# Attention: splitting the read-out of the transposed probabilities by PSUM bank, with its semaphores on ACT, DVE and PE

A Trainium2 kernel in raw Bass, reviewed for correctness before it was run.

## The reference

~~~python
import jax, jax.numpy as jnp
from jax import lax
import numpy as np
D_MODEL = 1024
BATCH = 1
SEQ = 512
DEPTH = 2
CTX_LEN = 256
GRID_W = 64
HEAD_DIM = 64
A_HEADS = 6
A_KV_HEADS = 2
B_HEADS = 6
B_KV_HEADS = 2
C_GROUPS = 4
C_GROUP_DIM = 64
A_Q = A_HEADS * HEAD_DIM
A_KV = A_KV_HEADS * HEAD_DIM
B_Q = B_HEADS * HEAD_DIM
B_KV = B_KV_HEADS * HEAD_DIM
C_WIDTH = C_GROUPS * C_GROUP_DIM
MIX_WIDTH = A_Q + B_Q + C_WIDTH
D_IN = A_Q + 2 * A_KV + B_Q + 2 * B_KV + C_WIDTH
WINDOW = 128
BLOCK = 128
D_FF = 2816
ROPE_THETA = 10000.0
NORM_EPS = 1e-6
N_MOD = 9
NEG_INF = -1e30
kernel_name = "hybrid_window_axial_fourier_macaron_dit"
def rms_norm(x, g):
    xf = x.astype(jnp.float32)
    y = xf * lax.rsqrt(jnp.mean(xf * xf, axis=-1, keepdims=True) + NORM_EPS)
    return (y * g.astype(jnp.float32)).astype(x.dtype)
def modulate(x, shift, scale):
    return x * (1 + scale) + shift
def swiglu(x, w_gate, w_up, w_down):
    return (jax.nn.silu(x @ w_gate) * (x @ w_up)) @ w_down
def axial_rope_angles(length):
    t = jnp.arange(length)
    row = (t // GRID_W).astype(jnp.float32)
    col = (t % GRID_W).astype(jnp.float32)
    half = HEAD_DIM // 2
    inv = ROPE_THETA ** (-jnp.arange(0, half, 2, dtype=jnp.float32) / half)
    return row[:, None] * inv, col[:, None] * inv
def _rotate_half(x, ang):
    n2 = x.shape[-1] // 2
    cos = jnp.cos(ang)[:, None, :]
    sin = jnp.sin(ang)[:, None, :]
    x1, x2 = x[..., :n2], x[..., n2:]
    return jnp.concatenate([x1 * cos - x2 * sin, x2 * cos + x1 * sin], axis=-1)
def apply_axial_rope(x, ang_row, ang_col):
    xf = x.astype(jnp.float32)
    half = HEAD_DIM // 2
    out = jnp.concatenate([_rotate_half(xf[..., :half], ang_row),
                           _rotate_half(xf[..., half:], ang_col)], axis=-1)
    return out.astype(x.dtype)
def split_mixer_inputs(u):
    bn, length = u.shape[:2]
    sizes = (A_Q, A_KV, A_KV, B_Q, B_KV, B_KV, C_WIDTH)
    idx = [int(i) for i in np.cumsum(sizes)[:-1]]
    qa, ka, va, qb, kb, vb, uf = jnp.split(u, idx, axis=-1)
    heads = lambda t: t.reshape(bn, length, -1, HEAD_DIM)
    return heads(qa), heads(ka), heads(va), heads(qb), heads(kb), heads(vb), uf
def window_attention_latent(q, k, v, k_ctx, v_ctx, sink):
    bn, length = q.shape[:2]
    nb = length // BLOCK
    g = A_HEADS // A_KV_HEADS
    span = BLOCK + 2 * WINDOW
    scale = HEAD_DIM ** -0.5
    qb = q.reshape(bn, nb, BLOCK, A_KV_HEADS, g, HEAD_DIM)
    pad = ((0, 0), (WINDOW, WINDOW), (0, 0), (0, 0))
    kp, vp = jnp.pad(k, pad), jnp.pad(v, pad)
    def band(t):
        return jnp.concatenate(
            [t[:, s:s + length].reshape(bn, nb, BLOCK, A_KV_HEADS, HEAD_DIM) for s in (0, BLOCK, 2 * BLOCK)],
            axis=2)
    kb, vb = band(kp), band(vp)
    s_band = jnp.einsum('bnqkgd,bnskd->bnkgqs', qb, kb, preferred_element_type=jnp.float32) * scale
    s_ctx = jnp.einsum('bnqkgd,bskd->bnkgqs', qb, k_ctx, preferred_element_type=jnp.float32) * scale
    qpos = jnp.arange(nb)[:, None, None] * BLOCK + jnp.arange(BLOCK)[None, :, None]
    kpos = jnp.arange(nb)[:, None, None] * BLOCK - WINDOW + jnp.arange(span)[None, None, :]
    valid = (jnp.abs(kpos - qpos) <= WINDOW) & (kpos >= 0) & (kpos < length)
    s_band = jnp.where(valid[None, :, None, None], s_band, NEG_INF)
    sink_l = jnp.broadcast_to(sink.astype(jnp.float32).reshape(1, 1, A_KV_HEADS, g, 1, 1),
                              s_band.shape[:-1] + (1,))
    p = jax.nn.softmax(jnp.concatenate([s_band, s_ctx, sink_l], axis=-1), axis=-1)
    lc = k_ctx.shape[1]
    p_band = p[..., :span].astype(v.dtype)
    p_ctx = p[..., span:span + lc].astype(v.dtype)
    o = (jnp.einsum('bnkgqs,bnskd->bnqkgd', p_band, vb)
         + jnp.einsum('bnkgqs,bskd->bnqkgd', p_ctx, v_ctx))
    return o.reshape(bn, length, A_Q)
def global_attention_latent(q, k, v, k_ctx, v_ctx):
    bn, length = q.shape[:2]
    nb = length // BLOCK
    g = B_HEADS // B_KV_HEADS
    scale = HEAD_DIM ** -0.5
    qb = q.reshape(bn, nb, BLOCK, B_KV_HEADS, g, HEAD_DIM).transpose(1, 0, 2, 3, 4, 5)
    def one_block(qblk):
        s_lat = jnp.einsum('bqkgd,bskd->bkgqs', qblk, k, preferred_element_type=jnp.float32) * scale
        s_ctx = jnp.einsum('bqkgd,bskd->bkgqs', qblk, k_ctx, preferred_element_type=jnp.float32) * scale
        p = jax.nn.softmax(jnp.concatenate([s_lat, s_ctx], axis=-1), axis=-1).astype(v.dtype)
        return (jnp.einsum('bkgqs,bskd->bqkgd', p[..., :length], v)
                + jnp.einsum('bkgqs,bskd->bqkgd', p[..., length:], v_ctx))
    o = lax.map(one_block, qb)
    return o.transpose(1, 0, 2, 3, 4, 5).reshape(bn, length, B_Q)
def ctx_attention(q, k, v, sink=None):
    bn, lc, hq, _ = q.shape
    hk = k.shape[2]
    g = hq // hk
    qg = q.reshape(bn, lc, hk, g, HEAD_DIM)
    s = jnp.einsum('bqkgd,bskd->bkgqs', qg, k, preferred_element_type=jnp.float32) * (HEAD_DIM ** -0.5)
    if sink is not None:
        sink_l = jnp.broadcast_to(sink.astype(jnp.float32).reshape(1, hk, g, 1, 1), s.shape[:-1] + (1,))
        s = jnp.concatenate([s, sink_l], axis=-1)
    p = jax.nn.softmax(s, axis=-1)[..., :lc].astype(v.dtype)
    o = jnp.einsum('bkgqs,bskd->bqkgd', p, v)
    return o.reshape(bn, lc, hq * HEAD_DIM)
def fourier_mix(u, w_four):
    bn, length = u.shape[:2]
    ug = u.astype(jnp.float32).reshape(bn, length, C_GROUPS, C_GROUP_DIM)
    f = jnp.fft.fft2(ug, axes=(1, 3), norm='ortho').real.astype(u.dtype)
    return jnp.einsum('blgc,gcd->blgd', f, w_four).reshape(bn, length, C_WIDTH)
def trunk_layer(h, hc, c, c_ctx, p, ang_row, ang_col, update_ctx):
    mod = (jax.nn.silu(c) @ p['w_ada'] + p['b_ada'])[:, None, :]
    mod_c = jax.nn.silu(c_ctx) @ p['w_ada'] + p['b_ada']
    s1, sc1, g1, s2, sc2, g2, s3, sc3, g3 = jnp.split(mod, N_MOD, axis=-1)
    s1c, sc1c, g1c, s2c, sc2c, g2c, s3c, sc3c, g3c = jnp.split(mod_c, N_MOD, axis=-1)
    h = h + 0.5 * g1 * swiglu(modulate(rms_norm(h, p['g_ffn1']), s1, sc1), p['w1_gate'], p['w1_up'], p['w1_down'])
    hc = hc + 0.5 * g1c * swiglu(modulate(rms_norm(hc, p['g_ffn1']), s1c, sc1c), p['w1_gate'], p['w1_up'], p['w1_down'])
    qa, ka, va, qb, kb, vb, uf = split_mixer_inputs(modulate(rms_norm(h, p['g_mix']), s2, sc2) @ p['w_in'])
    qa_c, ka_c, va_c, qb_c, kb_c, vb_c, uf_c = split_mixer_inputs(
        modulate(rms_norm(hc, p['g_mix']), s2c, sc2c) @ p['w_in'])
    qb, kb = rms_norm(qb, p['g_qn']), rms_norm(kb, p['g_kn'])
    qb_c, kb_c = rms_norm(qb_c, p['g_qn']), rms_norm(kb_c, p['g_kn'])
    qa, ka = apply_axial_rope(qa, ang_row, ang_col), apply_axial_rope(ka, ang_row, ang_col)
    qb, kb = apply_axial_rope(qb, ang_row, ang_col), apply_axial_rope(kb, ang_row, ang_col)
    o = jnp.concatenate([
        window_attention_latent(qa, ka, va, ka_c, va_c, p['sink']),
        global_attention_latent(qb, kb, vb, kb_c, vb_c),
        fourier_mix(uf, p['w_four']),
    ], axis=-1) @ p['w_out']
    h = h + g2 * o
    h = h + 0.5 * g3 * swiglu(modulate(rms_norm(h, p['g_ffn2']), s3, sc3), p['w2_gate'], p['w2_up'], p['w2_down'])
    if update_ctx:
        oc = jnp.concatenate([
            ctx_attention(qa_c, ka_c, va_c, p['sink']),
            ctx_attention(qb_c, kb_c, vb_c),
            fourier_mix(uf_c, p['w_four']),
        ], axis=-1) @ p['w_out']
        hc = hc + g2c * oc
        hc = hc + 0.5 * g3c * swiglu(modulate(rms_norm(hc, p['g_ffn2']), s3c, sc3c),
                                     p['w2_gate'], p['w2_up'], p['w2_down'])
    return h, hc
def setup_inputs(seed: int = 0) -> dict:
    key = jax.random.key(seed)
    ks = jax.random.split(key, 24)
    f32 = jnp.float32
    nrm = lambda k, shape, s: jax.random.normal(k, shape, f32) * s
    gain = lambda k, shape: 1.0 + 0.02 * jax.random.normal(k, shape, f32)
    D, L = DEPTH, D_MODEL
    return {
        'x': nrm(ks[0], (BATCH, SEQ, D_MODEL), 1.0),
        'c': nrm(ks[1], (BATCH, D_MODEL), 1.0),
        'ctx': nrm(ks[2], (BATCH, CTX_LEN, D_MODEL), 1.0),
        'c_ctx': nrm(ks[3], (D_MODEL,), 1.0),
        'w_ada': nrm(ks[4], (D, L, N_MOD * L), 0.5 * L ** -0.5),
        'b_ada': nrm(ks[5], (D, N_MOD * L), 0.01),
        'g_ffn1': gain(ks[6], (D, L)),
        'g_mix': gain(ks[7], (D, L)),
        'g_ffn2': gain(ks[8], (D, L)),
        'w_in': nrm(ks[9], (D, L, D_IN), L ** -0.5),
        'g_qn': gain(ks[10], (D, HEAD_DIM)),
        'g_kn': gain(ks[11], (D, HEAD_DIM)),
        'sink': nrm(ks[12], (D, A_HEADS), 0.5),
        'w_four': nrm(ks[13], (D, C_GROUPS, C_GROUP_DIM, C_GROUP_DIM), C_GROUP_DIM ** -0.5),
        'w_out': nrm(ks[14], (D, MIX_WIDTH, L), MIX_WIDTH ** -0.5),
        'w1_gate': nrm(ks[15], (D, L, D_FF), L ** -0.5),
        'w1_up': nrm(ks[16], (D, L, D_FF), L ** -0.5),
        'w1_down': nrm(ks[17], (D, D_FF, L), D_FF ** -0.5),
        'w2_gate': nrm(ks[18], (D, L, D_FF), L ** -0.5),
        'w2_up': nrm(ks[19], (D, L, D_FF), L ** -0.5),
        'w2_down': nrm(ks[20], (D, D_FF, L), D_FF ** -0.5),
        'g_final': gain(ks[21], (L,)),
    }
def reference(x, c, ctx, c_ctx, w_ada, b_ada, g_ffn1, g_mix, g_ffn2, w_in, g_qn, g_kn, sink, w_four,
              w_out, w1_gate, w1_up, w1_down, w2_gate, w2_up, w2_down, g_final):
    length = x.shape[1]
    ang_row, ang_col = axial_rope_angles(length)
    h, hc = x, ctx
    for l in range(DEPTH):
        p = {
            'w_ada': w_ada[l], 'b_ada': b_ada[l], 'g_ffn1': g_ffn1[l], 'g_mix': g_mix[l], 'g_ffn2': g_ffn2[l],
            'w_in': w_in[l], 'g_qn': g_qn[l], 'g_kn': g_kn[l], 'sink': sink[l], 'w_four': w_four[l],
            'w_out': w_out[l], 'w1_gate': w1_gate[l], 'w1_up': w1_up[l], 'w1_down': w1_down[l],
            'w2_gate': w2_gate[l], 'w2_up': w2_up[l], 'w2_down': w2_down[l],
        }
        h, hc = trunk_layer(h, hc, c, c_ctx, p, ang_row, ang_col, update_ctx=(l < DEPTH - 1))
    return rms_norm(h, g_final)
_drawn_inputs = setup_inputs
def setup_inputs(seed=0):
    import zlib
    import numpy as np
    out = dict(_drawn_inputs(seed))
    spreads = {}
    factors = {'ctx': 2.857,
     'b_ada': 5.073,
     'g_ffn1': 8.0,
     'g_mix': 8.0,
     'g_ffn2': 8.0,
     'g_qn': 8.0,
     'g_kn': 8.0,
     'sink': 8.0,
     'g_final': 2.748}
    for name, (base, spread) in spreads.items():
        noise = np.random.default_rng([zlib.crc32(name.encode()), seed]).standard_normal(out[name].shape)
        drawn = base * np.exp(spread * noise) if base else spread * noise
        out[name] = __import__('jax').numpy.asarray(drawn.astype(out[name].dtype))
    for name, factor in factors.items():
        out[name] = (out[name] * factor).astype(out[name].dtype)
    return out
~~~

## The kernel before

This version passed the check below.

Parts that the change does not touch are left out, as marked.

~~~python
from contextlib import ExitStack
import numpy as np
import concourse.bass as bass
from concourse import mybir
F32 = mybir.dt.float32
F32R = mybir.dt.float32r
BF16 = mybir.dt.bfloat16
ALU = mybir.AluOpType
ACT = mybir.ActivationFunctionType
AX = mybir.AxisListType
P = 128
D_MODEL, SEQ, CTX, DEPTH, D_FF = 1024, 512, 256, 2, 2816
GRID_W, HD, N_MOD = 64, 64, 9
NORM_EPS, NEG_INF, ROPE_THETA = 1e-6, -1e30, 10000.0
TOK = SEQ + CTX
KD = D_MODEL // P
NF = D_FF // P
BOUNDS = (0, 5, 9, 13, 17, 22)
GROUPS = len(BOUNDS) - 1
ROOM = 5
PLAIN = 2
W_IN_TILES, W_OUT_TILES = 12, 8
PIECE = 4 * P
WHOLE_TILE = ((0, 4), (4, 8))
PIECES, RAWS, AHEAD = 5, 7, 4
SCALE = float(HD) ** -0.5
ADA_COLS = 384
FIRST_UNITS = 4
UC = ADA_COLS // P
FIRST_TILES = FIRST_UNITS * UC
EARLY = 2 * KD - FIRST_TILES
HALF = KD // 2
MODC = N_MOD * KD
MOD_TILES = DEPTH * MODC
KB, QB, KA, QA, VA, VB, UF = 0, (1, 2, 3), 4, (5, 6, 7), 8, 9, (10, 11)
ROPED = 8
P_RING, LAG = 4, 3
# ... lines 38 to 43 left out
X_STEPS = 2 * KD
# ... lines 45 to 129 left out
            for unit in self.stages[n]["units"]:
                if nxt < end and unit[0] >= (PLAIN + 2 if len(unit) == 1 else 0) and unit[0] < (NF - 1 if len(unit) == 1 else GROUPS - 1):
                    self.ada[(n, *unit)] = nxt
                    nxt += 1
            assert nxt == end
        self.first_ada = {n: min(i for key, i in self.ada.items() if key[0] == n) for n in (0, 2, 3)}
        self.ada_before = {}
        for (n, *unit), i in self.ada.items():
            if (i + 2) in [v for key, v in self.ada.items() if key[0] == n]:
                s = self.stages[n]
                split = s["pair"][unit[0]] + 7 if len(unit) == 1 else s["down"][tuple(unit)] + len(self.parts(unit[0])) + AHEAD
                r = min(r for r in range(RAWS, len(self.raws)) if self.raws[r - RAWS][1] > split)
                self.ada_before.setdefault(r, []).append(i + 2)
    @staticmethod
    def parts(g):
        return [(0, 4)] if BOUNDS[g + 1] - BOUNDS[g] == 4 else [(0, 3), (3, 5)]
def score_tiles(layer):
    blocks = 6 if layer < DEPTH - 1 else 4
    return [(b, kv, q, g) for b in range(2) for kv in range(2) for q in range(blocks) for g in range(3)]
def turned_from(i, nb):
    return (i % 2) * (3 * SEQ - nb * P)
def key_blocks(branch, q):
    if q >= 4:
        return []
    return list(range(max(0, q - 1), min(3, q + 1) + 1)) if branch == 0 else [0, 1, 2, 3]
def build(nc, x_t, ctx_t, c_cols, c_rows, w_first, w_turned, b_ada, gains, g_final, qk_gain, sink, w_in, w_four, w_out,
          w_gu, w_down, rope, dft_chan, dft_lat, dft_ctx, out):
    plan = Plan()
    stages = plan.stages
    ctx = ExitStack()
    with ctx:
        sem_of = {}
        def sem(name):
            sem_of[name] = ctx.enter_context(nc.semaphore(name))
            return sem_of[name]
        at = [nc.sbuf_base + 31 & ~31]
        def sb(name, shape, dt=F32, offset=None):
            size = int(np.prod(shape[1:])) * (2 if dt == BF16 else 4)
            if offset is None:
                offset = at[0]
                at[0] += size + 31 & ~31
            return nc.alloc_sbuf_tensor_at(name, shape, dt, offset=offset)
        h = sb("h", [P, KD, TOK])
# ... lines 173 to 255 left out
        scratch = nc.dram_tensor("qk_parts", [8, 2, P, TOK], F32).ap()
        ring = [ctx.enter_context(nc.psum_tensor(f"ring{i}", [P, 1024], F32)) for i in range(2)]
        row = ctx.enter_context(nc.psum_tensor("row", [P, 2048], F32))
        side = row[:, 0:1024]
        bank = [row[:, 1536:2048], row[:, 1024:1536]]
        cond_wide = row[:].rearrange("p (c n) -> p c n", c=2)
        const_loaded, more_loaded = sem("const_loaded"), sem("more_loaded")
        x_loaded, ctx_loaded = [sem(f"x_loaded{i}") for i in range(HALF)], sem("ctx_loaded")
# ... lines 264 to 281 left out
        resid_done, sq_done, acc_done, ssq_ready = sem("resid_done"), sem("sq_done"), sem("acc_done"), sem("ssq_ready")
        std_done, inv_done, vec_ready = sem("std_done"), sem("inv_done"), sem("vec_ready")
        part_done, part_resid = sem("part_done"), sem("part_resid")
        rwide = [sem("rwide_first"), sem("rwide_second")]
        rstd_spread = [sem("rstd_spread_first"), sem("rstd_spread_second")]
        t1_ready, mod_done, x_ready = sem("t1_ready"), sem("mod_done"), sem("x_ready")
        pos_loaded = sem("pos_loaded")
        tab_loaded, wf_zeroed, wf_loaded = sem("tab_loaded"), sem("wf_zeroed"), sem("wf_loaded")
        evac_done, four_mm, four_ready = sem("evac_done"), sem("four_mm"), sem("four_ready")
        v_turned, vhi_done, v_ready = sem("v_turned"), sem("vhi_done"), sem("v_ready")
        f1_done, v1_even, v1_odd = sem("f1_done"), sem("v1_even"), sem("v1_odd")
        f2_done, fodd_done, fsum_done = sem("f2_done"), sem("fodd_done"), sem("fsum_done")
        bn_done, bstd_done, brstd_done, unorm_done = sem("bn_done"), sem("bstd_done"), sem("brstd_done"), sem("unorm_done")
        bwide_done, head_spread = sem("bwide_done"), sem("head_spread")
        sqh_done, rot_done, rope_done, qhi_done, qlo_done = sem("sqh_done"), sem("rot_done"), sem("rope_done"), sem("qhi_done"), sem("qlo_done")
        stored = [sem("stored_even"), sem("stored_odd")]
        stack_loaded = [sem("stack_loaded_even"), sem("stack_loaded_odd")]
        sc_done, nm_ready, exp_done = sem("sc_done"), sem("nm_ready"), sem("exp_done")
        inv_ready = sem("inv_ready")
        scaled_dve, scaled_pool = sem("scaled_dve"), sem("scaled_pool")
        p_turned, pth_done, pt_ready, pv_done = sem("p_turned"), sem("pth_done"), sem("pt_ready"), sem("pv_done")
        corr_done, osum_done, ohi_done, olo_done = sem("corr_done"), sem("osum_done"), sem("ohi_done"), sem("olo_done")
        fhi_done, flo_done = sem("fhi_done"), sem("flo_done")
        out_ready, out_stored = sem("out_ready"), sem("out_stored")
        CONSTS = 11
        def scaled(si):
            k, g = divmod(si, 3)
            return (scaled_dve, k + 1) if g == 0 else (scaled_pool, 2 * k + g)
        def fourier_banks(c):
            return (row[:, 0:512], row[:, 512:1024]) if c == 0 else (row[:, 1024:1536], bank[0])
        def slot_free(eng, s, r):
            name, value = s["release"][r]
            eng.wait_ge(sem_of[name], value)
        FFN_INDEX = {s["n"]: i for i, s in enumerate([s for s in stages if s["kind"] != "mix"])}
        def at_of(i):
            return i - max(b for b in BOUNDS if b <= i)
        def pair_ring(i):
            first = max(PLAIN, max(b for b in BOUNDS if b <= i))
            return ((0 if i < BOUNDS[1] else 1) + i - first) % 2
        def down_ring(g, d):
            return (1 - pair_ring(BOUNDS[g + 1] - 1) + d) % 2
        def pair_banks(i, w2):
            return ring[pair_ring(i)][:, 0:w2], ring[0][:, 512:512 + w2], ring[1][:, 512:512 + w2]
        def weights(q, a, b):
            kind, i, at = plan.slot[q][0:3]
            pair = {"ring": (whi, wlo), "ffn": late_ffn, "mix": late_mix}[kind]
            return [w[:, i, at + a:at + b] for w in pair]
        def late_at(s):
            return (1, 3, 4) if s["kind"] == "mix" else (1, 2, 3, 4)
        def square_count(s, d, p):
            return s["squares"] + d + 1 + (KD - s["whole"] if p == 1 and d >= s["whole"] else 0)
        def sum_count(s, d, p):
            return s["sums"] + d + 1 + (KD - 1 - s["whole"] if p == 1 and d >= s["whole"] else 0)
        def even_odd(a):
            return a.rearrange("p (b e q) -> p b e q", e=2, q=P)
        def t_parts(s):
            parts = [(t1_lat[:], 0, 0, SEQ)]
            return parts + [(t1_ctx[:], 1, SEQ, TOK)] if s["width"] == TOK else parts
        def out_done(s, d):
            if s["kind"] == "mix":
                return s["tile"][W_IN_TILES + d] + 2
            return s["down"][GROUPS - 1, d] + len(plan.parts(GROUPS - 1))
        def out_ring(s, d):
            return (len(s["tiles"]) + d) % 2 if s["kind"] == "mix" else down_ring(GROUPS - 1, d)
        def previous_sums(k):
            x, i = divmod(k - 1, NF - PLAIN)
            return [s for s in stages if s["kind"] != "mix"][x]["pair"][PLAIN + i]
        def t_before(n):
            return sum(len(t_parts(s)) for s in stages[:n] if s["kind"] != "mix")
        def out_counts(layer):
            before = sum(len(score_tiles(l)) // 3 for l in range(layer))
            per = len(score_tiles(layer)) // 6
            return before + per, before + 2 * per
        block = ctx.enter_context(nc.Block())
        @block.sync
        def _(sp):
            sp.dma_start(cond[:], c_cols).then_inc(const_loaded, 16)
            sp.dma_start(bias_ada[:], b_ada).then_inc(const_loaded, 16)
            def source(kind, *at):
                if kind == "gu":
                    w, f, u, half = at
                    return w_gu[w, f, u][:, half * PIECE:(half + 1) * PIECE]
                if kind == "down":
                    w, d, a, b = at
                    return w_down[w, d][:, a * P:b * P]
                layer, j, half = at
                return (w_in if kind == "in" else w_out)[layer, j][:, half * PIECE:(half + 1) * PIECE]
            def load_w(first, count=1):
                for r in range(first, first + count):
                    for i in plan.ada_before.get(r, ()):
                        load_ada(i)
# ... lines 373 to 466 left out
        def pool_ffn(pool, s, sum_squares):
            n = s["n"]
            loaded = lambda r: pool.wait_ge(w_loaded[r % RAWS], 16 * (r // RAWS + 1))
            def sums(i):
# ... lines 471 to 479 left out
                if k > 0:
                    pool.wait_ge(wlo_ready, previous_sums(k) + 3)
                pool.tensor_tensor(s_two[:], s_one[:], raw[:, a11 % RAWS], ALU.subtract).then_inc(s_done, 1)
                pool.tensor_tensor(raw[:, a21 % RAWS], raw[:, a11 % RAWS], raw[:, a21 % RAWS], ALU.subtract).then_inc(s_done, 1)
                return k, q, a11, a12
            def last_sum(k, q, a11, a12):
                loaded(a12)
                pool.wait_ge(s_done, 4 * k + 3)
                pool.wait_ge(wlo_ready, q + 1)
                pool.tensor_tensor(raw[:, a11 % RAWS], raw[:, a12 % RAWS], s_two[:], ALU.subtract).then_inc(s_done, 1)
            pool.wait_ge(x_ready, X_STEPS * (n + 1))
            last_sum(*sums(PLAIN))
# ... lines 492 to 505 left out
        def _(pool):
# ... lines 507 to 542 left out
            for s in stages:
                layer, n, ow = s["layer"], s["n"], s["out_width"]
                if s["kind"] == "mix":
# ... lines 546 to 558 left out
                    def split_out(k, issued):
# ... lines 560 to 569 left out
                        pool.tensor_tensor(xl[here, 3 * b:3 * b + 3, cols], o,
                                           xh[here, 3 * b:3 * b + 3, cols].bitcast(F32), ALU.subtract).then_inc(olo_done, 1)
                    for i, (b, kv, q, g) in enumerate(s["tiles"]):
                        if g == 0:
                            continue
                        si = s["scores"] + i
                        lo = SEQ - P * len(key_blocks(b, q))
                        pool.wait_ge(inv_ready, si + 1)
                        pool.tensor_scalar(prob[:, i % P_RING, lo:TOK], prob[:, i % P_RING, lo:TOK], row_inv[:, i % 8:i % 8 + 1], None,
                                           ALU.mult).then_inc(scaled_pool, 1)
# ... lines 580 to 588 left out
        def act_w_in(act, s, split_hi):
# ... lines 590 to 592 left out
            def round_qk(q):
                width = w_in_width(layer, q)
                act.wait_ge(rope_done, 2 * (q0 + q) + 2)
                if q0 + q >= 2:
                    act.wait_ge(stored[q % 2], 32 * ((q0 + q) // 2))
                act.activation(qkh[:, q % 2, 0:width], roped[:, q % 2, 0:width], ACT.Copy).then_inc(qhi_done, 1)
            def head_std(j):
                n_ = 2 * w_in_width(layer, j) // P
# ... lines 601 to 611 left out
            for j in range(W_IN_TILES):
# ... lines 613 to 615 left out
                if j == 6:
                    act.wait_ge(four_mm, layer + 1)
                    act.activation(four[:].rearrange("p c n -> p (c n)"), bank[0][:, 0:4 * P], ACT.Copy).then_inc(four_ready, 1)
                if j == UF[1]:
                    round_values(0)
# ... lines 621 to 623 left out
                if j in UF:
                    act.activation(uf[:, j % 2, 0:width], ring[j % 2][:, 0:width], ACT.Copy).then_inc(evac_done, 1)
                else:
                    last = act.activation(un[:, j % 2, 0:width], ring[j % 2][:, 0:width], ACT.Copy, scale=SCALE if j in QA else 1.0)
# ... lines 628 to 637 left out
        def act_fourier(act, layer, between):
            for blk in (0, 2, 4):
                act.wait_ge(f1_done, 6 * layer + blk + 1)
                act.activation(v1[:, blk].rearrange("p c n -> p (c n)"), bank[0][:, 0:4 * P], ACT.Copy).then_inc(v1_even, 1)
            for c in range(2):
                wd = w_in_width(layer, UF[0])
# ... lines 644 to 646 left out
                act.wait_ge(f2_done, 2 * layer + c + 1)
                act.activation(fodd[:, c, 0:wo], odd[:, 0:wo], ACT.Copy).then_inc(fodd_done, 1)
                if c == 0:
                    round_fourier(act, layer, 0)
        def round_fourier(act, layer, c):
            wd = w_in_width(layer, UF[0])
            act.wait_ge(fsum_done, 2 * layer + c + 1)
            act.activation(xh[:, 6 + c, 0:wd], fsum[:, c, 0:wd], ACT.Copy).then_inc(fhi_done, 1)
        def act_ffn(act, s, split_hi, add_shift, widen_rows, square_after):
            n, layer, width, p0 = s["n"], s["layer"], s["width"], s["pairs"]
# ... lines 657 to 666 left out
            def round_product(i):
                act.wait_ge(prod_done, p0 + i + 1)
                act.activation(act_hi[:, at_of(i), 0:width], c1[:, 0:width], ACT.Copy).then_inc(ahi_done, 1)
            def round_turned(x):
                parts = t_parts(s)
                for p, (t1, c, a, b) in enumerate(parts):
# ... lines 673 to 680 left out
                    if x != 2:
                        act.activation(dst, src, ACT.Copy).then_inc(thi_done, 1)
                    else:
                        act.wait_ge(step_ready, FFN_INDEX[n] + 1)
# ... lines 685 to 705 left out
            for unit in s["units"][PLAIN:]:
# ... lines 707 to 723 left out
                if k > 0:
                    act.wait_ge(comb_done, 3 * k)
                act.activation(m1[:, 0:w2], a_bank, ACT.Copy).then_inc(copy_done, 1)
                if open_pair is not None:
                    round_product(open_pair)
                open_pair = i
                ahead(q + 1)
                act.wait_ge(piece_used, q + 2)
                act.activation(m5[:, 0:w2], c_bank, ACT.Copy).then_inc(copy_done, 1)
                ahead(q + 2)
                act.wait_ge(piece_used, q + 3)
                act.activation(u2[:, 0:w2], a_bank, ACT.Copy).then_inc(copy_done, 1)
                if i == PLAIN:
                    round_turned(3)
# ... lines 738 to 746 left out
        def _(act):
            def split_hi(first, count=1):
                for q in range(first, first + count):
# ... lines 750 to 761 left out
                    src = raw[:, r % RAWS] if r is not None else (s_one if sums % 4 == 1 else s_two)[:]
                    act.activation(weights(q, 0, cols)[0], src[:, 0:cols], ACT.Copy).then_inc(whi_ready, 1)
            def square(s, d, p, a, b):
                if d >= 2:
# ... lines 766 to 839 left out
            def read_row(u):
                act.wait_ge(ada_row_mm, u + 1)
                if u >= 2:
                    act.wait_ge(first_turned, u - 1)
                act.activation(ada_rows[:, u % 2], ring[0][0:2, u % 2 * SEQ:u % 2 * SEQ + ADA_COLS], ACT.Copy).then_inc(ada_row_read, 1)
            read_row(0)
            read_row(1)
# ... lines 847 to 857 left out
            for l in range(DEPTH):
                last = act.activation(qkg[:, 2 * l:2 * l + 1], qkg[:, 2 * l:2 * l + 1], ACT.Copy, scale=SCALE)
            last.then_inc(qkg_ready, 1)
            norm(0, TOK, 0, 0)
            def square_after(s, d):
                before = s["resid"] + (0 if s["kind"] == "mix" else (GROUPS - 1) * KD)
                if d < s["whole"]:
                    act.wait_ge(resid_done, before + d + 1)
# ... lines 866 to 869 left out
            for s in stages:
                layer, n, width, ow = s["layer"], s["n"], s["width"], s["out_width"]
                if s["kind"] == "mix":
                    act_w_in(act, s, split_hi)
                    tiles = s["tiles"]
                    for i in range(len(tiles) + LAG + 6):
                        if i == 2:
                            act_fourier(act, layer, lambda: split_hi(s["tile"][W_IN_TILES + 1], 2))
                        if i == 4:
                            round_fourier(act, layer, 1)
                        j = i - LAG
                        if 0 <= j < len(tiles):
                            b, kv, q, g = tiles[j]
                            sj, tr = s["scores"] + j, (s["scores"] + j) // 3
                            nb = len(key_blocks(b, q)) + 2
                            act.wait_ge(p_turned, sj + 1)
                            if j == 3:
                                act.wait_ge(flo_done, 2 * layer + 2)
                            if g == 0 and j // 3 >= 2:
                                act.wait_ge(pv_done, tr - 1)
                            c0 = turned_from(j, nb)
                            act.activation(pth[:, j // 3 % 2, 0:nb, g * P:(g + 1) * P],
                                           row[:, c0:c0 + nb * P].rearrange("p (n q) -> p n q", q=P), ACT.Copy).then_inc(pth_done, 1)
                        k = i - LAG - 5
                        if k >= 0 and k % 3 == 0 and k // 3 < len(tiles) // 3:
                            b, kv, q, g = tiles[k]
                            tr = s["scores"] // 3 + k // 3
                            here, there = slice(kv * HD, kv * HD + HD), slice((1 - kv) * HD, (1 - kv) * HD + HD)
                            act.wait_ge(pv_done, tr + 1)
                            act.activation(corr[here, k // 3 % 2], bank[0][there, 0:3 * P], ACT.Copy).then_inc(corr_done, 1)
                        if i < len(tiles):
                            b, kv, q, g = tiles[i]
                            si = s["scores"] + i
                            lo = SEQ - P * len(key_blocks(b, q))
                            act.wait_ge(nm_ready, si + 1)
                            if i == 2:
                                act.wait_ge(f1_done, 6 * (layer + 1))
                            if i >= P_RING:
                                act.wait_ge(p_turned, si - P_RING + 1)
                            lo -= b == 0
                            act.activation(prob[:, i % P_RING, lo:TOK], ring[i % 2][:, lo:TOK], ACT.Exp,
                                           bias=neg_max[:, i % 4:i % 4 + 1],
                                           accum_out=row_sum[:, i % 4:i % 4 + 1]).then_inc(exp_done, 1)
                    act.preload_act_table(ACT.Sqrt)
# ... lines 914 to 920 left out
                if n + 1 < len(stages):
                    nx = stages[n + 1]
                    norm(n + 1, nx["width"], nx["layer"], 1 if nx["kind"] == "mix" else 0, s)
                else:
                    norm(n + 1, SEQ, None, None, s)
        def dve_w_in(dve, s, split_lo):
# ... lines 927 to 953 left out
            def rest_qk(q):
                width = w_in_width(layer, q)
                dve.wait_ge(qhi_done, q0 + q + 1)
                dve.tensor_tensor(qkl[:, q % 2, 0:width], roped[:, q % 2, 0:width], qkh[:, q % 2, 0:width].bitcast(F32),
                                  ALU.subtract).then_inc(qlo_done, 1)
            def rest_values(b):
                for half, (a, n_) in enumerate(((0, 4), (4, 2))):
# ... lines 961 to 979 left out
        def dve_fourier(dve, layer, between):
# ... lines 981 to 984 left out
            for c in range(2):
# ... lines 986 to 988 left out
                for n_, o, e0, o0 in ((SEQ, 0, 0, 0), (CTX, SEQ, SEQ // 2 + 1, SEQ // 2))[:2 if wd == TOK else 1]:
                    hn = n_ // 2
                    dve.tensor_tensor(fsum[:, c, o:o + hn], even[:, e0:e0 + hn], fodd[:, c, o0:o0 + hn], ALU.add)
                    dve.tensor_copy(fsum[:, c, o + hn:o + hn + 1], even[:, e0 + hn:e0 + hn + 1])
                    last = dve.tensor_tensor(fsum[:, c, o + n_ - 1:o + hn:-1], even[:, e0 + 1:e0 + hn], fodd[:, c, o0 + 1:o0 + hn], ALU.subtract)
                last.then_inc(fsum_done, 1)
                if c == 0:
                    rest_of_fourier(dve, layer, 0)
        def rest_of_fourier(dve, layer, c):
            wd = w_in_width(layer, UF[0])
            dve.wait_ge(fhi_done, 2 * layer + c + 1)
            dve.tensor_tensor(xl[:, 6 + c, 0:wd], fsum[:, c, 0:wd], xh[:, 6 + c, 0:wd].bitcast(F32), ALU.subtract).then_inc(flo_done, 1)
        def dve_attention(dve, s, split_lo):
            layer, tiles = s["layer"], s["tiles"]
            for i in range(len(tiles) + LAG + 6):
# ... lines 1004 to 1007 left out
                if i < len(tiles):
                    b, kv, q, g = tiles[i]
                    si = s["scores"] + i
                    lo = SEQ - P * len(key_blocks(b, q)) - (b == 0)
                    dve.wait_ge(sc_done, si + 1)
                    dve.reduce_max(neg_max[:, i % 4:i % 4 + 1], ring[i % 2][:, lo:TOK], AX.X,
                                   negate=True).then_inc(nm_ready, 1)
                j = i - 1
                if 0 <= j < len(tiles):
                    sj = s["scores"] + j
                    dve.wait_ge(exp_done, sj + 1)
                    if j >= 8:
                        dve.wait_ge(*scaled(sj - 8))
                    dve.reciprocal(row_inv[:, j % 8:j % 8 + 1], row_sum[:, j % 4:j % 4 + 1]).then_inc(inv_ready, 1)
                    b, kv, q, g = tiles[j]
                    if g == 0:
                        dve.wait_ge(inv_ready, sj + 1)
                        lo = SEQ - P * len(key_blocks(b, q))
                        dve.tensor_scalar(prob[:, j % P_RING, lo:TOK], prob[:, j % P_RING, lo:TOK], row_inv[:, j % 8:j % 8 + 1], None,
                                          ALU.mult).then_inc(scaled_dve, 1)
                j = i - LAG
                if 0 <= j < len(tiles):
                    b, kv, q, g = tiles[j]
                    sj = s["scores"] + j
                    nb = len(key_blocks(b, q)) + 2
                    c0 = turned_from(j, nb)
                    dve.wait_ge(pth_done, sj + 1)
                    part = slice(g * P, (g + 1) * P)
                    dve.tensor_tensor(ptl[:, j // 3 % 2, 0:nb, part], row[:, c0:c0 + nb * P].rearrange("p (n q) -> p n q", q=P),
                                      pth[:, j // 3 % 2, 0:nb, part].bitcast(F32), ALU.subtract).then_inc(pt_ready, 1)
                k = i - LAG - 5
                if k >= 0 and k % 3 == 0 and k // 3 < len(tiles) // 3:
                    b, kv, q, g = tiles[k]
                    tr = s["scores"] // 3 + k // 3
                    here = slice(kv * HD, kv * HD + HD)
                    dve.wait_ge(corr_done, tr + 1)
                    if k >= 6:
                        dve.wait_ge(olo_done, tr - 1)
                    dve.tensor_tensor(osum[here, k // 3 % 2], bank[0][here, 0:3 * P], corr[here, k // 3 % 2],
                                      ALU.add).then_inc(osum_done, 1)
        def dve_ffn(dve, s, split_lo, ada_slot, ada_slot_end, ada_bias, one_gate, residual, early_residual):
            n, layer, width, p0 = s["n"], s["layer"], s["width"], s["pairs"]
            end = stages[n + 1]["first"] if n + 1 < len(stages) else len(plan.pieces)
            w2, done, stage = width // 2, t_before(n), 0 if s["kind"] == "ffn1" else 2
            shift = MODC * layer + 3 * KD * stage
            c1_even, c1_odd = even_odd(c1[:, 0:width])[:, :, 0], even_odd(c1[:, 0:width])[:, :, 1]
            in_blocks = lambda a: a.rearrange("p (b q) -> p b q", q=P)
            def ahead(q):
                if q + AHEAD < end:
                    split_lo(q + AHEAD)
            def product_odd(i):
# ... lines 1059 to 1070 left out
            def rest_product(i):
                dve.wait_ge(ahi_done, p0 + i + 1)
                dve.tensor_tensor(act_lo[:, at_of(i), 0:width], c1[:, 0:width], act_hi[:, at_of(i), 0:width].bitcast(F32),
                                  ALU.subtract).then_inc(alo_done, 1)
            def turned_sum(x):
                parts = t_parts(s)
                for p, (t1, c, a, b) in enumerate(parts):
                    v = t1.rearrange("p k (b e q) -> p (k b) e q", e=2, q=P)
                    nb = (b - a) // P // 2 * HALF
# ... lines 1080 to 1085 left out
                    if x > 0:
                        dve.wait_ge(traw_done, 4 * done + len(parts) * (x - 1) + p + 1)
                    dve.tensor_tensor(out, in0, in1, ALU.subtract).then_inc(traw_done, 1)
            def rest_turned(x):
                parts = t_parts(s)
                for p, (t1, c, a, b) in enumerate(parts):
# ... lines 1092 to 1098 left out
                    if x != 2:
                        dve.tensor_tensor(lo, src, hi.bitcast(F32), ALU.subtract).then_inc(tlo_done, 1)
                        continue
                    for k in range(HALF):
# ... lines 1103 to 1123 left out
            for unit in s["units"][PLAIN:]:
# ... lines 1125 to 1164 left out
                dve.wait_ge(alo_done, p0 + i)
                dve.tensor_tensor(c1_even, in_blocks(b_bank), in_blocks(m1[:, 0:w2]), ALU.add).then_inc(comb_done, 1)
                if i > PLAIN:
                    ahead(q + 4)
# ... lines 1169 to 1181 left out
        def _(dve):
            def split_lo(first, count=1):
                for q in range(first, first + count):
# ... lines 1185 to 1187 left out
                    w_h, w_l = weights(q, 0, cols)
                    dve.tensor_tensor(w_l, src[:, 0:cols], w_h.bitcast(F32), ALU.subtract).then_inc(wlo_ready, 1)
            def ada_columns(i, tile, rows, junk):
                for c, done in ((0, ada_lat_done), (1, ada_ctx_done)):
# ... lines 1192 to 1227 left out
            def norm(n, width, layer, stage, before=None):
# ... lines 1229 to 1265 left out
                for p, (a, b, o, c) in enumerate(halves(width)):
                    base = X_STEPS * n + KD * p
                    dve.wait_ge(rstd_spread[p], n + 1)
                    for d in range(KD + 1):
# ... lines 1270 to 1277 left out
                        if d >= 1:
# ... lines 1279 to 1282 left out
                            dve.scalar_tensor_tensor(out=xl[:, e, a:b], in0=t1, scalar=modv[:, c, shift:shift + 1],
                                                     in1=xh[:, e, a:b].bitcast(F32), op0=ALU.add, op1=ALU.subtract).then_inc(x_ready, 1)
                        if late and d in late_at(before):
                            late_residual(before, late.pop(0))
# ... lines 1287 to 1350 left out
        def pe_mixer(pe, s, product, product_pair, last_products):
# ... lines 1352 to 1427 left out
            def scores(i):
                b, kv, q, g = tiles[i]
                keys = key_blocks(b, q)
                lo = SEQ - P * len(keys)
                z = i // (len(tiles) // 4)
# ... lines 1433 to 1437 left out
                if keys:
                    k0 = keys[0] * P
                    edges = []
                    if b == 0:
                        if keys[0] == q - 1:
                            edges.append((0, lo))
                        if keys[-1] == q + 1:
                            edges.append((1, SEQ - P))
                    for part in range(2):
                        pe.matmul(out[:, lo:SEQ], query, k2[:, z % 2, part, k0:k0 + SEQ - lo], start=(part == 0),
                                  stop=(part == 1 and not edges))
                    for m, (e, col) in enumerate(edges):
                        pe.matmul(out[:, col:col + P], ident_b[:], band_mask[:, e], start=False, stop=(m == len(edges) - 1))
                for part in range(2):
                    last = pe.matmul(out[:, SEQ:TOK], query, k2[:, z % 2, part, SEQ:TOK], start=(part == 0), stop=(part == 1))
                if b == 0:
                    sc = 6 * layer + 3 * kv + g
                    last = pe.matmul(out[:, lo - 1:lo], ident[:], sinks[:, sc:sc + 1], start=True, stop=True)
                last.then_inc(sc_done, 1)
            def turn_probs(i):
                b, kv, q, g = tiles[i]
                si = s["scores"] + i
                nb = len(key_blocks(b, q)) + 2
                lo, c0 = TOK - nb * P, turned_from(i, nb)
                pe.wait_ge(*scaled(si))
                if i >= 2:
                    pe.wait_ge(pt_ready, si - 1)
                else:
                    pe.wait_ge(fsum_done, 2 * layer + 2)
                shared = [m for m in range(nb) if SEQ <= c0 + m * P < 2 * SEQ]
                for m in [m for m in range(nb) if m not in shared] + shared:
                    if i >= 1 and shared and m == shared[0]:
                        pe.wait_ge(pt_ready, si)
                    last = pe.transpose(row[:, c0 + m * P:c0 + (m + 1) * P], prob[:, i % P_RING, lo + m * P:lo + (m + 1) * P], ident[:])
                last.then_inc(p_turned, 1)
            def weigh_values(k, part):
                b, kv, q, g = tiles[3 * k]
                tr = s["scores"] // 3 + k
                keys = key_blocks(b, q) + [4, 5]
                if part == 0:
                    pe.wait_ge(pt_ready, s["scores"] + 3 * k + 3)
                    pe.wait_ge(v_ready, 4 * (layer + 1))
                    if k >= 1:
                        pe.wait_ge(osum_done, tr)
                for m in range(len(keys) * part // 3, len(keys) * (part + 1) // 3):
                    for pt in (pth, ptl):
                        last = pe.matmul(bank[0][:, 0:3 * P], v2[:, b, keys[m], kv * P:(kv + 1) * P], pt[:, k % 2, m, :],
                                         start=(m == 0 and pt is pth), stop=(m == len(keys) - 1 and pt is ptl))
                if part == 2:
                    last.then_inc(pv_done, 1)
            ready = dict(zip((0, 3), out_counts(layer)))
            ready[6] = 2 * layer + 2
            def out_part(d, ks):
                out, q = ring[out_ring(s, d)], out_at[d]
                if ks[0] == 6:
                    slot_free(pe, s, out_r + d)
                    pe.wait_ge(wlo_ready, q + 2)
                for k in ks:
                    if k in ready:
                        pe.wait_ge(flo_done if k == 6 else olo_done, ready[k])
                    w_h, w_l = weights(q + k // 4, k % 4 * P, (k % 4 + 1) * P)
                    for m, (w, x) in enumerate(((w_h, xh), (w_h, xl), (w_l, xh))):
                        for lo, hi in spans(s["out_width"]):
                            last = pe.matmul(out[:, lo:hi], w, x[:, k, lo:hi], start=(k == 6 and m == 0), stop=(k == 5 and m == 2))
# ... lines 1502 to 1616 left out
        def _(pe):
            def product(out, q, parts, xs_hi, xs_lo, width, k_wait=None):
                for j, (k0, k1) in enumerate(parts):
# ... lines 1620 to 1628 left out
                    last.then_inc(piece_used, 1)
            def part_product(k, out, q, parts, xs_hi, xs_lo, part):
                a, b, o, _ = part
                j, k0 = [(j, p[0]) for j, p in enumerate(parts) if p[0] <= k < p[1]][0]
# ... lines 1633 to 1661 left out
            def product_pair(s, q, width):
# ... lines 1663 to 1682 left out
                for part in range(2):
                    for u in range(2):
# ... lines 1685 to 1688 left out
                        if (part, u) != (0, 1):
                            last.then_inc(piece_used, 2 if (part, u) == (1, 0) else 1)
            def sum_chunks(n, width, p):
                a, b, o, _ = halves(width)[p]
# ... lines 1693 to 1771 left out
def kernel(**inputs):
# ... lines 1773 to 1781 left out
    arrays = {
# ... lines 1783 to 1791 left out
        "qk_gain": c(np.tile(np.stack([a["g_qn"], a["g_kn"]], 1).reshape(DEPTH * 2, HD), (1, 2)).T),
# ... lines 1793 to 1801 left out
    args = {k: nc.dram_tensor(k, v.shape, mybir.dt.from_np(v.dtype), kind="ExternalInput").ap() for k, v in arrays.items()}
    out = nc.dram_tensor("out", (P, KD, SEQ), F32, kind="ExternalOutput").ap()
# ... lines 1804 to 1807 left out
~~~

## The change

Consecutive score tiles transpose their probabilities into opposite ends of three PSUM banks, and the wide tiles of both parities meet in the middle bank. The change makes ACT and DVE read the blocks in that middle bank first and signal them on two new semaphores, `pth_shared` and `pt_shared`. PE can then start the next tile's transposes into the middle bank once those blocks have been read, instead of waiting for the whole previous tile. The arithmetic and the contents of `pth` and `ptl` stay the same.

~~~diff
--- before.py
+++ after.py
@@ -147,8 +147,11 @@
     blocks = 6 if layer < DEPTH - 1 else 4
     return [(b, kv, q, g) for b in range(2) for kv in range(2) for q in range(blocks) for g in range(3)]
 def turned_from(i, nb):
     return (i % 2) * (3 * SEQ - nb * P)
+def shared_blocks(i, nb):
+    c0 = turned_from(i, nb)
+    return [m for m in range(nb) if SEQ <= c0 + m * P < 2 * SEQ]
 def key_blocks(branch, q):
     if q >= 4:
         return []
     return list(range(max(0, q - 1), min(3, q + 1) + 1)) if branch == 0 else [0, 1, 2, 3]
@@ -299,8 +302,9 @@
         sc_done, nm_ready, exp_done = sem("sc_done"), sem("nm_ready"), sem("exp_done")
         inv_ready = sem("inv_ready")
         scaled_dve, scaled_pool = sem("scaled_dve"), sem("scaled_pool")
         p_turned, pth_done, pt_ready, pv_done = sem("p_turned"), sem("pth_done"), sem("pt_ready"), sem("pv_done")
+        pth_shared, pt_shared = sem("pth_shared"), sem("pt_shared")
         corr_done, osum_done, ohi_done, olo_done = sem("corr_done"), sem("osum_done"), sem("ohi_done"), sem("olo_done")
         fhi_done, flo_done = sem("fhi_done"), sem("flo_done")
         out_ready, out_stored = sem("out_ready"), sem("out_stored")
         CONSTS = 11
@@ -347,8 +351,12 @@
             x, i = divmod(k - 1, NF - PLAIN)
             return [s for s in stages if s["kind"] != "mix"][x]["pair"][PLAIN + i]
         def t_before(n):
             return sum(len(t_parts(s)) for s in stages[:n] if s["kind"] != "mix")
+        def shared_before(s, i):
+            tiles = [(n, t) for z in stages[:s["n"]] if z["kind"] == "mix" for n, t in enumerate(z["tiles"])]
+            tiles += list(enumerate(s["tiles"]))[:i]
+            return sum(1 for n, (b, kv, q, g) in tiles if shared_blocks(n, len(key_blocks(b, q)) + 2))
         def out_counts(layer):
             before = sum(len(score_tiles(l)) // 3 for l in range(layer))
             per = len(score_tiles(layer)) // 6
             return before + per, before + 2 * per
@@ -887,10 +895,15 @@
                                 act.wait_ge(flo_done, 2 * layer + 2)
                             if g == 0 and j // 3 >= 2:
                                 act.wait_ge(pv_done, tr - 1)
                             c0 = turned_from(j, nb)
-                            act.activation(pth[:, j // 3 % 2, 0:nb, g * P:(g + 1) * P],
-                                           row[:, c0:c0 + nb * P].rearrange("p (n q) -> p n q", q=P), ACT.Copy).then_inc(pth_done, 1)
+                            def turned_hi(m0, m1):
+                                return act.activation(pth[:, j // 3 % 2, m0:m1, g * P:(g + 1) * P],
+                                                      row[:, c0 + m0 * P:c0 + m1 * P].rearrange("p (n q) -> p n q", q=P), ACT.Copy)
+                            mid = shared_blocks(j, nb)
+                            if mid:
+                                turned_hi(mid[0], mid[-1] + 1).then_inc(pth_shared, 1)
+                            turned_hi(*((0, nb) if not mid else (0, mid[0]) if mid[0] else (mid[-1] + 1, nb))).then_inc(pth_done, 1)
                         k = i - LAG - 5
                         if k >= 0 and k % 3 == 0 and k // 3 < len(tiles) // 3:
                             b, kv, q, g = tiles[k]
                             tr = s["scores"] // 3 + k // 3
@@ -1030,12 +1043,18 @@
                     b, kv, q, g = tiles[j]
                     sj = s["scores"] + j
                     nb = len(key_blocks(b, q)) + 2
                     c0 = turned_from(j, nb)
+                    part = slice(g * P, (g + 1) * P)
+                    def turned_lo(m0, m1):
+                        return dve.tensor_tensor(ptl[:, j // 3 % 2, m0:m1, part], row[:, c0 + m0 * P:c0 + m1 * P].rearrange("p (n q) -> p n q", q=P),
+                                                 pth[:, j // 3 % 2, m0:m1, part].bitcast(F32), ALU.subtract)
+                    mid = shared_blocks(j, nb)
+                    if mid:
+                        dve.wait_ge(pth_shared, shared_before(s, j + 1))
+                        turned_lo(mid[0], mid[-1] + 1).then_inc(pt_shared, 1)
                     dve.wait_ge(pth_done, sj + 1)
-                    part = slice(g * P, (g + 1) * P)
-                    dve.tensor_tensor(ptl[:, j // 3 % 2, 0:nb, part], row[:, c0:c0 + nb * P].rearrange("p (n q) -> p n q", q=P),
-                                      pth[:, j // 3 % 2, 0:nb, part].bitcast(F32), ALU.subtract).then_inc(pt_ready, 1)
+                    turned_lo(*((0, nb) if not mid else (0, mid[0]) if mid[0] else (mid[-1] + 1, nb))).then_inc(pt_ready, 1)
                 k = i - LAG - 5
                 if k >= 0 and k % 3 == 0 and k // 3 < len(tiles) // 3:
                     b, kv, q, g = tiles[k]
                     tr = s["scores"] // 3 + k // 3
@@ -1463,20 +1482,21 @@
                 if i >= 2:
                     pe.wait_ge(pt_ready, si - 1)
                 else:
                     pe.wait_ge(fsum_done, 2 * layer + 2)
-                shared = [m for m in range(nb) if SEQ <= c0 + m * P < 2 * SEQ]
+                shared = shared_blocks(i, nb)
                 for m in [m for m in range(nb) if m not in shared] + shared:
                     if i >= 1 and shared and m == shared[0]:
-                        pe.wait_ge(pt_ready, si)
+                        pe.wait_ge(pt_shared, shared_before(s, i))
                     last = pe.transpose(row[:, c0 + m * P:c0 + (m + 1) * P], prob[:, i % P_RING, lo + m * P:lo + (m + 1) * P], ident[:])
                 last.then_inc(p_turned, 1)
             def weigh_values(k, part):
                 b, kv, q, g = tiles[3 * k]
                 tr = s["scores"] // 3 + k
                 keys = key_blocks(b, q) + [4, 5]
                 if part == 0:
                     pe.wait_ge(pt_ready, s["scores"] + 3 * k + 3)
+                    pe.wait_ge(pt_shared, shared_before(s, 3 * k + 3))
                     pe.wait_ge(v_ready, 4 * (layer + 1))
                     if k >= 1:
                         pe.wait_ge(osum_done, tr)
                 for m in range(len(keys) * part // 3, len(keys) * (part + 1) // 3):
~~~

## The check

The check is the build for the chip, then a run in the instruction-level simulator with its race detector on. The run must end, and the outputs must be finite and agree with the reference within bounds. The ways it can end:

A. it passes
B. a data race: two accesses to the same memory (SBUF, PSUM or DRAM) that nothing orders, a PSUM bank conflict among them
C. a semaphore race: a wait that different increments can meet, or an increment or clear that is not ordered with a wait and can change what the wait sees
D. deadlock or hang: instructions wait on each other for ever, whether the build finds the cycle, the simulator stops, or the run times out
E. NaN or inf turns up in an output or on the way
F. wrong values: finite, but they differ from the reference by more than the check allows
G. a read of memory that was never written or still holds another tile's data, or an access out of bounds
H. the build refuses the kernel: no space, an operand or instruction that the hardware rules do not allow, or a check of the builder such as low-precision accumulation
I. the chip stops the program with an error

## The review, before the run

**Geometry.** `turned_from` gives column 0 for even tiles and 1536 − 128·nb for odd ones. `shared_blocks` selects the blocks in columns 512 to 1023, which is bank 1 of `row`.
- nb = 6, even: blocks 4,5 are shared and the rest (0,4) is bank 0. Odd: c0 = 768, blocks 0,1 are shared and the rest (2,6) is bank 2.
- nb = 5, even: block 4 is shared. Odd: c0 = 896, block 0 is shared and the rest (1,5) is bank 2.
- nb = 4 and nb = 2: no shared block, everything in bank 0 or bank 2.

The shared blocks are therefore always a prefix or a suffix. `(0, mid[0]) if mid[0] else (mid[-1] + 1, nb)` covers exactly the remainder, so `pth` and `ptl` have no hole. The remainder never touches bank 1.

**Bank 1 reuse, the riskiest point.** PE used to wait for `pt_ready` of tile i−1. It now waits `pe.wait_ge(pt_shared, shared_before(s, i))`.
- The last increment counted is the DVE subtract of the latest earlier tile that used bank 1.
- That subtract followed `dve.wait_ge(pth_shared, shared_before(s, j + 1))`, so the ACT read of the same blocks is also complete.
- What may still be in flight is the remainder of tile i−1, in the opposite parity's bank. PE writing bank 1 meets no reader there.

**Banks 0 and 2.** The non-shared transposes still wait `pt_ready, si - 1`, so tile i−2 (same parity) is fully read. `pt_ready` now sits on the second DVE op, which follows the shared one in order. ACT and DVE cannot meet in one bank either: DVE reads bank 1 of tile j while ACT reads its remainder in bank 0 or 2. ACT's shared read of a later tile needs `p_turned`, which PE gives only after `pt_shared`.

**First trips.** Tiles 0 to 2 of a layer have nb = 4. The first shared tile is i = 3, where `shared_before` is 0 in layer 0, so the wait passes at once. Bank 1 was last the Fourier `odd` bank. PE already waited `fsum_done, 2 * layer + 2` at tiles 0 and 1, which lies behind ACT's `fodd` read. `weigh_values(0, 0)` also waits for 0, and a zero threshold is an ordinary `wait_ge`.

**Counts.** Branch 0 has two blocks (q = 1, 2) with nb = 5, giving 2·3·2 = 12 tiles. Branch 1 has 4·3·2 = 24 with nb = 6. Both semaphores gain 36 per layer and end at 72. `shared_before` enumerates earlier mix stages with local indices, matching the parity used by `turned_from`, so layer 1 starts at 36. Each new semaphore has one incrementing engine and is never cleared.

**`pth` and `ptl` rings.** ACT's `pv_done, tr - 1` and `flo_done` waits precede the first `turned_hi`. DVE's early write to `ptl` follows `pth_shared` of the same tile, so it inherits both. `weigh_values` waits on both `pt_ready` and `pt_shared`. The `prob` ring still depends only on `p_turned`, which the last transpose raises.

**Deadlock.** ACT issues the two copies back to back and DVE consumes them in that order. PE's new wait is met no later than the old one, so no cycle is added.

**Build and numerics.** One-block operands are [128, 1, 128] on both sides. Each DVE op still has one PSUM input. The closures run immediately, before `g`, `j` or `c0` change. Two more semaphores should fit, though not every declaration is visible. Values are bit-identical to before.

**Least trusted place.** It is the relaxed wait in `turn_probs`, because the old one also ordered PE behind the remainder of tile i−1. The next user of that remainder's bank, tile i+1, waits `pt_ready` for tile i−1 itself, so the order is restored where it is needed.

Chances: A 93%, B 3%, C 1%, D 1%, E 0.3%, F 0.7%, G 0.3%, H 0.5%, I 0.2%.

Forecast: A

## The result

The version passed the check. It also gave the right result on a Trainium2 chip.

## Which parts matter

Each of these was run through the same check:

- the change without its part at lines 891 to 892 (from `act.activation(pth[:, j // 3 % 2, 0:nb, g * P:(g + 1) * P],`) of the kernel before: deadlocked ("DeadlockException: Deadlock detected! / simulate(): machine quiescent with 44 timeline(s) still parked — deadlock: /   core 0 I-10500: parked on SemWait { wait: SyncWait { sync_type: semaphore, id: 211, ant_name: Some("pth_shared"), wait_mode: sem_ge_imm, wait_value: Some(1), wait_reg: None }, receive_overhead_ns: 7 }")
- the change without its part at lines 1034 to 1037 (from `dve.wait_ge(pth_done, sj + 1)`) of the kernel before: deadlocked ("DeadlockException: Deadlock detected! / simulate(): machine quiescent with 39 timeline(s) still parked — deadlock: /   core 0 I-10580: parked on SemWait { wait: SyncWait { sync_type: semaphore, id: 208, ant_name: Some("pth_done"), wait_mode: sem_ge_imm, wait_value: Some(5), wait_reg: None }, receive_overhead_ns: 7 }")
- the change without its part at lines 1467 to 1479 (from `shared = [m for m in range(nb) if SEQ <= c0 + m * P < 2 * SEQ]`) of the kernel before: passed the check

## Why

The change holds because each of the three PSUM banks used by the turned probabilities keeps its own chain of waits, and the counts on both new semaphores come out exact. The row tensor spans four banks. Columns 0 to 511 are bank 0, 512 to 1023 are the shared bank 1, and 1024 to 1535 are bank 2.

**The shared bank.** PE writes it in `turn_probs` only after `pe.wait_ge(pt_shared, shared_before(s, i))`. The last increment counted, where there is one, is the DVE subtract of the latest earlier tile that used that bank; for a layer's first shared tile the order behind the Fourier reads rests on `pe.wait_ge(fsum_done, 2 * layer + 2)` at tiles 0 and 1. DVE issued that subtract after `dve.wait_ge(pth_shared, shared_before(s, j + 1))`, so the ACT read of the same blocks had also finished. The rest of tile i−1 may still be in flight, but it lies in the bank of the opposite parity.

**The outer banks.** Tile i's other blocks go where tile i−2's went, and `pe.wait_ge(pt_ready, si - 1)` is unchanged. `pt_ready` is raised by a tile's last DVE subtract, which in a split tile follows the shared one in DVE's order.

**The split itself.** With nb = 5 or 6 the shared blocks are the last ones of an even tile and the first ones of an odd tile. `(0, mid[0]) if mid[0] else (mid[-1] + 1, nb)` is therefore exactly the remainder. `pth` and `ptl` have no hole.

**The counts, and two left-out runs that agree with them.** Tiles 0 to 2 have nb = 4 and share nothing. Tile 3 (q = 1, g = 0, nb = 5, c0 = 896) is the first shared one, so `shared_before(s, 4)` is 1 in layer 0.
- With the ACT part left out, ACT makes one copy and raises only `pth_done`. In code order, DVE for tile 3 reaches its `pth_shared` wait before any subtract, and the only increment was in the missing ACT part. The run parked on `pth_shared` at wait value 1, which matches tile 3.
- With the DVE part left out, `pt_shared` is never raised. PE passes tile 3 with a threshold of 0. At tile 4 (nb = 5, even, block 4 shared) it reaches a wait for 1 before the last transpose that would raise `p_turned`. ACT's copy of tile 4 then waits for `p_turned`, and DVE waits for `pth_done`. The run parked on `pth_done` at 5, which is tile 4 if `s["scores"]` starts at 0. The message shows only that waiter; PE's place is worked out from the code.

**The PE part is not needed for a right result.** With it left out, PE waits `pt_ready, si` as before and `weigh_values` waits on `pt_ready` without the `pt_shared` wait, and the check passed. The old wait is the stronger one. The race detector thus accepted `pt_ready` alone as covering both DVE subtracts of a tile. The PE part relaxes the wait in `turn_probs` and adds the `pt_shared` wait in `weigh_values`.

**Slips that would break it (not run).** Using `shared_before(s, i + 1)` in `turn_probs` would make PE at tile 3 wait for the reading of blocks it has not yet written, a deadlock. Using `shared_before(s, j)` in the DVE wait would let DVE read `pth` while ACT is still writing it, a race. Moving `pt_ready` to the shared subtract would free an outer bank too early.

**Not settled.** No run removes the `pt_shared` wait in `weigh_values` by itself, so the runs do not show whether it matters beside the relaxed `turn_probs`. No timing is shown, so the gain is unknown.

## On a chip

This version also gave the right result on a Trainium2 chip, so what stays open is margin: nothing shown says how many chip runs were made. The Trainium skill's page on PSUM says two engines in one bank and quadrant at the same time raise a collision error, and that near the edge of the overlap reads can go wrong without the error. In this read-out the printed waits keep two engines from being in one bank at the same time, so safety there rests on those waits and not on timing.

## The review in hindsight

The forecast was right. The deciding step was the one on bank 1: "What may still be in flight is the remainder of tile i−1, in the opposite parity's bank." Together with the unchanged `pt_ready, si - 1` wait, it closes the relaxed wait that the review named as least trusted.

The count of 36 per layer and the first shared tile at i = 3 were also worked out before any run. The parked values 1 on `pth_shared` and 5 on `pth_done` in the two left-out runs fit that first shared tile; they do not test the 36.

The review relied on "`pt_ready` now sits on the second DVE op, which follows the shared one in order". The run without the PE part bears this out in the simulator, since there `pt_ready` alone guards both subtracts.

One argument was thinner than the rest. The deadlock paragraph covers DVE's `pth_shared` wait by the order of ACT's copies and PE's relaxed wait by the old one, but it does not argue the new `pt_shared` wait in `weigh_values`. The conclusion still holds, because ACT raises `pth_shared` before `pth_done` of the same tile, and `weigh_values` counts only tiles up to 3k + 2, whose reads it already needs.

## What to carry to other kernels

When one read-out is split into two signalled parts, check per PSUM bank that the next writer waits for the last reader of that bank, and that the two parts together cover every block. When increments occur only on some trips, count the first trip that increments and compare it with the first threshold above zero. A new wait needs its increment on the other engine in the same change: leaving out either the ACT or the DVE side here left a wait without its increment and deadlocked, while leaving `pt_shared` without a waiter and keeping the older, stronger wait on PE still passed.
